# A change to a kernel

A Trainium2 kernel in Tile. Each change is traced through the code before it is run; then its result is given, and at the end why.

## The inputs

From the reference program:

~~~python
D_MODEL = 1024
BATCH = 1
SEQ = 512
DEPTH = 1
N_BRANCH = 4
BRANCH_WIDTH = 512
EPS = 1e-6
Q_BLOCK = 128
GM_GROUPS = 4
GM_CHUNK = 128
GM_GROUP_DIM = BRANCH_WIDTH // GM_GROUPS
DSA_HEADS = 4
DSA_HEAD_DIM = BRANCH_WIDTH // DSA_HEADS
DSA_LATENT = 128
IDX_HEADS = 4
IDX_DIM = 64
TOPK_MAX = 256
CONV_WIDTH = 3
FOX_HEADS = 4
FOX_HEAD_DIM = BRANCH_WIDTH // FOX_HEADS
W = BRANCH_WIDTH
IN_SPLITS = (
    W, W, W,
    W, DSA_LATENT, IDX_HEADS * IDX_DIM, IDX_DIM, IDX_HEADS, W,
    W, W, W, W,
    W, W, W, FOX_HEADS, W,
    N_BRANCH * D_MODEL,
)
IN_WIDTH = sum(IN_SPLITS)
kernel_name = "hybrid_parallel_gated_mixers"
_drawn_inputs = setup_inputs
def setup_inputs(seed: int = 0) -> dict:
    key = jax.random.key(seed)
    ks = jax.random.split(key, 16)
    f32 = jnp.float32
    nrm = lambda k, shp, sc: jax.random.normal(k, shp, f32) * sc
    return {
        'x': nrm(ks[0], (BATCH, SEQ, D_MODEL), 1.0),
        'norm_g': 1.0 + nrm(ks[1], (DEPTH, D_MODEL), 0.05),
        'w_in': nrm(ks[2], (DEPTH, D_MODEL, IN_WIDTH), D_MODEL ** -0.5),
        'gm_ln_g': 1.0 + nrm(ks[3], (DEPTH, W), 0.05),
        'gm_ln_b': nrm(ks[4], (DEPTH, W), 0.02),
        'gm_w_s': nrm(ks[5], (DEPTH, GM_GROUPS, GM_CHUNK, GM_CHUNK), GM_CHUNK ** -0.5),
        'gm_b_s': 1.0 + nrm(ks[6], (DEPTH, GM_GROUPS, GM_CHUNK), 0.1),
        'dsa_kv_g': 1.0 + nrm(ks[7], (DEPTH, DSA_LATENT), 0.05),
        'dsa_w_uk': nrm(ks[8], (DEPTH, DSA_HEADS, DSA_LATENT, DSA_HEAD_DIM), DSA_LATENT ** -0.5),
        'dsa_w_uv': nrm(ks[9], (DEPTH, DSA_HEADS, DSA_LATENT, DSA_HEAD_DIM), DSA_LATENT ** -0.5),
        'conv_w': nrm(ks[10], (DEPTH, CONV_WIDTH, W), CONV_WIDTH ** -0.5),
        'fox_b_f': jax.random.uniform(ks[11], (DEPTH, FOX_HEADS), f32, minval=1.0, maxval=4.0),
        'w_branch': nrm(ks[12], (DEPTH, N_BRANCH, W, D_MODEL), W ** -0.5),
        'w_out': nrm(ks[13], (DEPTH, D_MODEL, D_MODEL), 0.5 * D_MODEL ** -0.5),
        'final_g': 1.0 + nrm(ks[14], (D_MODEL,), 0.05),
    }
def setup_inputs(seed=0):
    import zlib
    import numpy as np
    out = dict(_drawn_inputs(seed))
    spreads = {}
    factors = {'gm_ln_g': 8.0, 'gm_ln_b': 51.332, 'gm_b_s': 3.536, 'dsa_kv_g': 8.0, 'fox_b_f': 29.088}
    for name, (base, spread) in spreads.items():
        noise = np.random.default_rng([zlib.crc32(name.encode()), seed]).standard_normal(out[name].shape)
        drawn = base * np.exp(spread * noise) if base else spread * noise
        out[name] = __import__('jax').numpy.asarray(drawn.astype(out[name].dtype))
    for name, factor in factors.items():
        out[name] = (out[name] * factor).astype(out[name].dtype)
    return out
~~~

## The kernel

This version passes the check below. Lines that stand in the diff are not repeated here, as marked.

~~~python
from contextlib import ExitStack
import concourse.bass as bass
import concourse.tile as tile
from concourse import mybir
from concourse.masks import make_identity
from concourse._compat import with_exitstack
F32 = mybir.dt.float32
F32R = mybir.dt.float32r
AF = mybir.ActivationFunctionType
ALU = mybir.AluOpType
AX = mybir.AxisListType
EPS = 1e-6
BIG = 1e30
TAKEN = -3e38
P = 128
S = 512
D = 1024
W = 512
NT = S // P
NK = D // P
NH = 4
TOPK = 128
A_U, A_V, A_Z = 0, 512, 1024
B_Q, B_C, B_QI, B_KI, B_WI, B_Z = 1536, 2048, 2176, 2432, 2496, 2500
C_B, C_C, C_X, C_Z = 3012, 3524, 4036, 4548
D_Q, D_K, D_V, D_F, D_Z = 5060, 5572, 6084, 6596, 6600
GATES = 7112
@with_exitstack
def hybrid_kernel(ctx: ExitStack, tc, x, norm_g, w_in, gm_ln_g, gm_ln_b, gm_w_s, gm_b_s,
                  dsa_kv_g, dsa_w_uk, dsa_w_uv, conv_w, fox_b_f, w_branch, w_out, final_g, out):
    nc = tc.nc
    x, w_in, out = x[0], w_in[0], out[0]
    PSUM = bass.MemoryType.PSUM
# ... lines 34 to 45 stand in the diff
        return sb.tile([P, cols], dtype, tag="tmp", name=name, bufs=9)
    def small(name, cols=1, bufs=4):
        return sb.tile([P, cols], F32, tag=name, name=name, bufs=bufs)
    def psum(name):
        return at.tile([P, S], F32, tag="at", name=name)
    def bcast_rows(src, n):
        return bass.AP(tensor=src.tensor, offset=src.offset, ap=[[0, P], [1, n]])
    def split(hi, lo, src, scale=None):
        if scale is None:
            nc.scalar.activation(hi, src, AF.Copy)
            nc.vector.tensor_tensor(lo, src, hi.bitcast(F32), op=ALU.subtract)
        else:
            nc.scalar.activation(hi, src, AF.Copy, scale=scale)
            nc.vector.scalar_tensor_tensor(lo, src, scale, hi.bitcast(F32),
                                           op0=ALU.mult, op1=ALU.subtract)
    def mm3(ps, lh, ll, rh, rl, start, stop):
        nc.tensor.matmul(ps, lh, rh, start=start, stop=False)
        nc.tensor.matmul(ps, lh, rl, start=False, stop=False)
        nc.tensor.matmul(ps, ll, rh, start=False, stop=stop)
    def rsqrt(dst, src, scale):
        v = small("rs_v")
        nc.vector.tensor_scalar(v, src, scale, EPS, op0=ALU.mult, op1=ALU.add)
        nc.gpsimd.tensor_tensor(dst, v, negh, op=ALU.pow)
    def raw_tile(shape, name):
        return wpool.tile(shape, F32, tag="raw", name=name, bufs=2)
    def load_w(col):
        raw = raw_tile([P, NK, 256], "raw")
        nc.sync.dma_start(raw, w_in[:, col:col + 256].rearrange("(k p) c -> p k c", p=P))
        return raw
    def wtiles(shape):
        return tuple(wpool.tile(shape, F32R, tag="w" + s, name="w" + s, bufs=4) for s in "hl")
    def unit(raw, s):
# ... lines 78 to 91 stand in the diff
        nc.sync.dma_start(raw, w[half * 512:(half + 1) * 512, cols].rearrange("(k p) c -> p k c", p=P))
        return raw
    def units_tm(w, cols):
        us = []
        for half in range(2):
            raw = load_tm(w, half, cols)
            for j in range(2):
                wh, wl = wtiles([P, 2, 512])
                split(wh, wl, raw[:, 2 * j:2 * j + 2, :])
                us.append((wh, wl))
        return us
    def term_tm(ps, ah, al, wh, wl, k):
# ... lines 104 to 137 stand in the diff
    nc.vector.memset(negh, -0.5)
    causal = const.tile([P, P], F32, name="causal")
    nc.gpsimd.memset(causal, 0.0)
    nc.gpsimd.affine_select(out=causal, in_=causal, compare_op=ALU.is_ge, fill=-BIG, base=0,
                            pattern=[[-1, P]], channel_multiplier=1)
    upf = tmp("upf")
    nc.gpsimd.memset(upf, 1.0)
# ... lines 145 to 156 stand in the diff
        nc.scalar.activation(xs, xt, AF.Square, accum_out=ss)
        rs = small("rs")
        rsqrt(rs, ss, 1.0 / D)
        nc.vector.scalar_tensor_tensor(xs, xt, rs, gB, op0=ALU.mult, op1=ALU.mult)
        for half in range(2):
            pt = at.tile([P, 4, P], F32, tag="at", name="pt")
            for j in range(4):
                k = half * 4 + j
# ... lines 165 to 177 stand in the diff
    bfB = const.tile([P, NH], F32, name="bfB")
    nc.gpsimd.dma_start(bfB, bcast_rows(fox_b_f, NH))
    gmp = big("gmp", F32)
    lgB, lbB, bsB, gw = (gmp[:, i, :] for i in range(4))
    nc.gpsimd.dma_start(lgB, bcast_rows(gm_ln_g, W))
# ... lines 183 to 249 stand in the diff
        ps = proj_fm(unit(rawq, u))
# ... lines 251 to 258 stand in the diff
    nc.scalar.activation(e_, na, AF.Exp)
    nc.vector.tensor_scalar(u_, e_, 1.0, None, op0=ALU.add)
    nc.scalar.activation(l_, u_, AF.Ln)
    nc.vector.tensor_scalar(d_, u_, 1.0, None, op0=ALU.subtract)
    nc.vector.tensor_scalar(z_, d_, 0.0, None, op0=ALU.is_equal)
    nc.vector.tensor_tensor(d_, d_, z_, op=ALU.add)
    nc.vector.reciprocal(d_, d_)
    nc.vector.tensor_tensor(d_, d_, e_, op=ALU.mult)
    nc.vector.tensor_tensor(l_, l_, d_, op=ALU.mult)
    nc.vector.tensor_tensor(z_, z_, e_, op=ALU.mult)
    nc.vector.tensor_tensor(l_, l_, z_, op=ALU.add)
    nc.vector.scalar_tensor_tensor(ls, f16, 0.0, l_, op0=ALU.min, op1=ALU.subtract)
# ... lines 271 to 276 stand in the diff
        for i in range(1, NT):
            n = (i + 1) * P
            sc = const.tile([P, n], F32, name="sc%d" % i)
            scs[i] = sc
            for h in range(NH):
                qih, qil = qis[h // 2]
                pp = slice((h % 2) * 64, (h % 2) * 64 + 64)
                ps = psum("dots")
                mm3(ps[:, :n], qih[pp, i * P:(i + 1) * P], qil[pp, i * P:(i + 1) * P],
# ... lines 286 to 377 stand in the diff
    gwt = sb.tile([P, NH, P], F32, tag="tmp", name="gwt", bufs=9)
# ... lines 379 to 393 stand in the diff
            mx = at.tile([P, NT, P], F32, tag="at", name="mx")
            gs = slice(g * P, (g + 1) * P)
            for c in range(NT):
                mm3(mx[:, c, :], vah[:, c, gs], val[:, c, gs], gwh[:, g, :], gwl[:, g, :],
# ... lines 398 to 454 stand in the diff
            kp = psum("kd_ps")
# ... lines 456 to 463 stand in the diff
        for s in range(2):
            ps = proj_fm(unit(rc, s))
# ... lines 466 to 548 stand in the diff
        xr = raw_tile([P, NT, 512], "xr")
        nc.sync.dma_start(xr, x[:, cs_].rearrange("(t p) c -> p t c", p=P))
        def contrib(ps, t, k):
            wh, wl = us[k // 2]
            mh, ml = mrg[k // 4]
# ... lines 554 to 565 stand in the diff
                    contrib(pss[t], t, k)
            for t in range(NT):
                finish(pss[t], t)
        else:
            fgB = raw_tile([P, D], "fgB")
            nc.sync.dma_start(fgB, bcast_rows(final_g, D))
            for t in range(NT):
                ps = mm.tile([P, S], F32, tag="mm", name="ps_o")
                for k in range(NK):
                    contrib(ps, t, k)
                finish(ps, t)
                ss = small("ss")
                nc.vector.tensor_tensor(ss, sq[:, t, 0:1], sq[:, t, 1:2], op=ALU.add)
# ... lines 579 to 585 stand in the diff
        'dsa_w_uv', 'conv_w', 'fox_b_f', 'w_branch', 'w_out', 'final_g']
_OUTS = [((1, 512, 1024), 'float32')]
def kernel(**inputs):
    import numpy as _np
    import concourse.bacc as _bacc
    import concourse.tile as _tile
    from concourse import mybir as _mybir
    from concourse.bass_utils import run_bass_kernel_spmd as _run
    nc = _bacc.Bacc("TRN2", target_bir_lowering=False, num_devices=1)
    arrays, args = {}, []
    for name in _INS:
        a = _np.ascontiguousarray(inputs[name])
        arrays[f"in_{name}_dram"] = a
        args.append(nc.dram_tensor(f"in_{name}_dram", a.shape, _mybir.dt.from_np(a.dtype), kind="ExternalInput").ap())
    for i, (shape, dtype) in enumerate(_OUTS):
        dt = _mybir.dt.from_np(_np.dtype(dtype))
        args.append(nc.dram_tensor(f"out_{i}_dram", shape, dt, kind="ExternalOutput").ap())
    with _tile.TileContext(nc) as tc:
        hybrid_kernel(tc, *args)
    r = _run(nc, [arrays], core_ids=[0])
    got = tuple(r.results[0][f"out_{i}_dram"] for i in range(len(_OUTS)))
    return got[0]
~~~

## The check

Each version is built for the chip and then run in the instruction-level simulator with its race detector on. The run must end, and the outputs must be finite and agree with the reference within bounds. A version can fail by a data race, a semaphore race, a deadlock, NaN or inf, wrong values, a read of memory that it has not written, or a refusal by the build. The simulator fills memory that was never written with NaN and refuses most reads of bytes that still belong to an earlier tile. Tile gives a tile its slot at its first write; tiles of one tag take their slots in the order in which the code first writes them, while other ready work may be reordered; a deadlock over slots is found when the kernel is built. The race detector takes semaphore waits and drains, with what follows from them, as order. Queue order serves between TensorE's matmuls and transposes, except in the row-tile case below; on another engine it does not order a compute instruction's write after an earlier compute instruction's read, whatever the distance. It also counts as data races, when nothing orders them, two engines on one PSUM bank and 32-partition quadrant, reads included; two matmuls from different row tiles of one tiling mode into one bank and quadrant; and two Pool instructions in which different Q7 cores both read or both write the same 16 partitions, the cores being counted from each operand's start partition. A wait on an engine's compute instruction covers its earlier compute instructions. Most reads of SBUF or PSUM bytes last written under another tensor's name are refused, padding included.

## Change 1, to the kernel above

~~~diff
--- before.py
+++ after.py
@@ -34,12 +34,14 @@
     const = ctx.enter_context(tc.tile_pool(name="const", bufs=1))
     wpool = ctx.enter_context(tc.tile_pool(name="wpool", bufs=1))
     sb = ctx.enter_context(tc.tile_pool(name="sb", bufs=1))
-    mm = ctx.enter_context(tc.tile_pool(name="mm", bufs=5, space=PSUM))
-    at = ctx.enter_context(tc.tile_pool(name="at", bufs=3, space=PSUM))
+    mm = ctx.enter_context(tc.tile_pool(name="mm", bufs=4, space=PSUM))
+    at = ctx.enter_context(tc.tile_pool(name="at", bufs=4, space=PSUM))
     def big(name, dtype=F32R, shape=(P, 4, 512)):
-        return sb.tile(list(shape), dtype, tag="big", name=name, bufs=10)
+        return sb.tile(list(shape), dtype, tag="big", name=name, bufs=8)
     def qk_tile(name, dtype=F32R, shape=(P, 4, 512)):
         return sb.tile(list(shape), dtype, tag="qk", name=name, bufs=2)
+    def pt_tile(name, dtype=F32R, shape=(P, 4, 512)):
+        return sb.tile(list(shape), dtype, tag="pt", name=name, bufs=2)
     def pair(name):
         return big(name + "h"), big(name + "l")
     def tmp(name, dtype=F32, cols=S):
@@ -78,14 +80,16 @@
         wh, wl = wtiles([P, NK, P])
         split(wh, wl, raw[:, :, s * P:(s + 1) * P])
         return wh, wl
-    def proj_fm(wu):
+    def proj_fm(wu, m=P):
         wh, wl = wu
         ps = mm.tile([P, S], F32, tag="mm", name="ps_fm")
         for k in range(NK):
-            nc.tensor.matmul(ps, wh[:, k, :], hh[:, k, :], start=(k == 0), stop=False)
-            nc.tensor.matmul(ps, wh[:, k, :], hl[:, k, :], start=False, stop=False)
+            nc.tensor.matmul(ps[:m], wh[:, k, :], hh[:, k, :], start=(k == 0), stop=False)
+            nc.tensor.matmul(ps[:m], wh[:, k, :], hl[:, k, :], start=False, stop=False)
+            if k == 4:
+                point()
         for k in range(NK):
-            nc.tensor.matmul(ps, wl[:, k, :], hh[:, k, :], start=False, stop=(k == NK - 1))
+            nc.tensor.matmul(ps[:m], wl[:, k, :], hh[:, k, :], start=False, stop=(k == NK - 1))
         return ps
     def load_tm(w, half, cols):
         raw = raw_tile([P, 4, 512], "rawt")
@@ -104,34 +108,31 @@
         nc.tensor.matmul(ps, ah, wh, start=(k == 0), stop=False)
         nc.tensor.matmul(ps, ah, wl, start=False, stop=False)
         nc.tensor.matmul(ps, al, wh, start=False, stop=(k == NK - 1))
-    queue = []
-    def step(n):
-        while n > 0 and queue:
+    topk_steps, attn_steps = [], []
+    rate = {"topk": 0, "attn": 0}
+    def step(q, n):
+        while n > 0 and q:
             try:
-                next(queue[0])
+                next(q[0])
                 n -= 1
             except StopIteration:
-                queue.pop(0)
-    def drain():
-        step(10 ** 6)
-    def sigmoid(ps, exp):
-        sg = tmp("sg")
-        if exp:
-            nc.scalar.activation(sg, ps, AF.Exp, scale=-1.0)
-            nc.gpsimd.tensor_scalar(sg, sg, 1.0, 1.0, op0=ALU.mult, op1=ALU.add)
-            nc.vector.reciprocal(sg, sg)
-        else:
-            nc.scalar.activation(sg, ps, AF.Sigmoid)
-        return sg
+                q.pop(0)
+    def point():
+        step(topk_steps, rate["topk"])
+        step(attn_steps, rate["attn"])
+    xts = [pt_tile("xt", F32, (P, 2, D)) for _ in range(2)]
+    xs2 = [qk_tile("xs", F32, (P, 2, D)) for _ in range(2)]
     gB = big("gB", F32, (P, D))
+    dvr = []
+    def load_x(t):
+        nc.sync.dma_start(xts[t // 2][:, t % 2, :], x[t * P:(t + 1) * P, :])
+    load_x(0)
     nc.scalar.dma_start(gB, bcast_rows(norm_g, D))
-    xts = [big("xt", F32, (P, 2, D)) for _ in range(2)]
-    for t in range(NT):
-        nc.sync.dma_start(xts[t // 2][:, t % 2, :], x[t * P:(t + 1) * P, :])
-        if t < 2:
-            if t == 0:
-                rawv = []
-            rawv.append(load_tm(w_in, t, slice(A_V, A_V + W)))
+    dvr.append(load_tm(w_in, 0, slice(D_V, D_V + W)))
+    load_x(1)
+    dvr.append(load_tm(w_in, 1, slice(D_V, D_V + W)))
+    load_x(2)
+    load_x(3)
     ident = const.tile([P, P], F32, name="ident")
     make_identity(nc, ident)
     negh = const.tile([P, 1], F32, name="negh")
@@ -145,12 +146,9 @@
     nc.gpsimd.affine_select(out=upf, in_=upf, compare_op=ALU.is_ge, fill=0.0, base=0,
                             pattern=[[1, S]], channel_multiplier=-1)
     up = const.tile([P, S], F32R, name="up")
-    nc.vector.tensor_copy(up, upf)
     hh = const.tile([P, NK, S], F32R, name="hh")
     hl = const.tile([P, NK, S], F32R, name="hl")
-    xs2 = [qk_tile("xs", F32, (P, 2, D)) for _ in range(2)]
-    va_w = []
-    for t in range(NT):
+    def norm_x(t):
         xt = xts[t // 2][:, t % 2, :]
         xs = xs2[t // 2][:, t % 2, :]
         ss = small("ss")
@@ -165,13 +163,20 @@
                 nc.tensor.transpose(pt[:, j, :], xs[:, k * P:(k + 1) * P], ident)
             split(hh[:, half * 4:half * 4 + 4, t * P:(t + 1) * P],
                   hl[:, half * 4:half * 4 + 4, t * P:(t + 1) * P], pt)
-        if t == 0:
-            for half in range(2):
-                wh, wl = pair("vaw")
-                for j in range(2):
-                    js = slice(2 * j, 2 * j + 2)
-                    split(wh[:, js, :], wl[:, js, :], rawv[half][:, js, :])
-                va_w.append((wh, wl))
+    dvw = []
+    def dv_half(half):
+        wh, wl = pair("dvw")
+        for j in range(2):
+            js = slice(2 * j, 2 * j + 2)
+            split(wh[:, js, :], wl[:, js, :], dvr[half][:, js, :])
+        dvw.append((wh, wl))
+    norm_x(0)
+    dv_half(0)
+    norm_x(1)
+    dv_half(1)
+    norm_x(2)
+    norm_x(3)
+    nc.vector.tensor_copy(up, upf)
     rows = tmp("rows", cols=P)[0:13, :]
     nc.gpsimd.dma_start(rows[0:12, :], conv_w[0].rearrange("j (t p) -> (j t) p", p=P))
     nc.gpsimd.dma_start(rows[12:13, :], dsa_kv_g)
@@ -183,67 +188,32 @@
     nc.gpsimd.dma_start(lbB, bcast_rows(gm_ln_b, W))
     nc.gpsimd.dma_start(bsB, bcast_rows(gm_b_s, W))
     nc.gpsimd.dma_start(gw.rearrange("t (g s) -> t g s", s=P), gm_w_s[0].rearrange("g t s -> t g s"))
-    vah, val = pair("va")
+    vfh, vfl = pair("vf")
     for t in range(NT):
-        ps = mm.tile([P, W], F32, tag="mm", name="ps_va")
+        ps = mm.tile([P, W], F32, tag="mm", name="ps_dv")
         ts_ = slice(t * P, (t + 1) * P)
         for k in range(NK):
-            wh, wl = va_w[k // 4]
+            wh, wl = dvw[k // 4]
             term_tm(ps, hh[:, k, ts_], hl[:, k, ts_], wh[:, k % 4, :], wl[:, k % 4, :], k)
-        st = small("st", 6)
-        nc.vector.bn_stats(out=st, in_=ps)
-        mv = small("mv", 2)
-        nc.vector.bn_aggr(out=mv, in_=st)
-        rs = small("rs")
-        rsqrt(rs, mv[:, 1:2], 1.0)
-        vn = tmp("vn")
-        nc.vector.tensor_scalar(vn, ps, mv[:, 0:1], rs, op0=ALU.subtract, op1=ALU.mult)
-        nc.gpsimd.tensor_tensor(vn, vn, lgB, op=ALU.mult)
-        nc.gpsimd.tensor_tensor(vn, vn, lbB, op=ALU.add)
-        split(vah[:, t, :], val[:, t, :], vn)
-    rawc = raw_tile([P, NK, 136], "rawc")
-    for c0, n, src in ((0, 128, B_C), (128, 4, B_WI), (132, 4, D_F)):
-        nc.sync.dma_start(rawc[:, :, c0:c0 + n],
+        split(vfh[:, t, :], vfl[:, t, :], ps)
+    rawc = raw_tile([P, NK, P], "rawc")
+    nc.sync.dma_start(rawc, w_in[:, B_C:B_C + P].rearrange("(k p) c -> p k c", p=P))
+    rawi = raw_tile([P, NK, 72], "rawi")
+    for c0, n, src in ((0, 68, B_KI), (68, 4, D_F)):
+        nc.sync.dma_start(rawi[:, :, c0:c0 + n],
                           w_in[:, src:src + n].rearrange("(k p) c -> p k c", p=P))
-    rawi = raw_tile([P, NK, 64], "rawi")
-    nc.sync.dma_start(rawi, w_in[:, B_KI:B_KI + 64].rearrange("(k p) c -> p k c", p=P))
-    wcs = []
-    for ks in (slice(0, 7), slice(7, 8)):
-        wh, wl = wtiles([P, ks.stop - ks.start, 136])
-        split(wh, wl, rawc[:, ks, :])
-        wcs += [(wh[:, k, :], wl[:, k, :]) for k in range(ks.stop - ks.start)]
-    prm_ps = psum("prm_ps")
-    nc.tensor.transpose(prm_ps[:, 0:13], rows, ident[0:13, 0:13])
-    prm = const.tile([P, 13], F32, name="prm")
-    nc.vector.tensor_copy(prm, prm_ps[:, 0:13])
-    kvg = prm[:, 12:13]
-    wi = const.tile([P, NT, NH], F32, name="wi")
-    fl = const.tile([P, NT, NH], F32, name="fl")
-    cts = psum("cts")
-    for t in range(NT):
-        ps = mm.tile([P, S], F32, tag="mm", name="ps_c")
-        ts_ = slice(t * P, (t + 1) * P)
-        for k in range(NK):
-            term_tm(ps[:, 0:136], hh[:, k, ts_], hl[:, k, ts_], *wcs[k], k)
-        nc.vector.tensor_copy(wi[:, t, :], ps[:, 128:132])
-        nc.vector.tensor_tensor(fl[:, t, :], ps[:, 132:136], bfB, op=ALU.add)
-        cs = tmp("cs", cols=P)
-        ss = small("ss")
-        nc.scalar.activation(cs, ps[:, 0:P], AF.Square, accum_out=ss)
-        rs = small("rs")
-        rsqrt(rs, ss, 1.0 / P)
-        nc.vector.tensor_scalar(cs, ps[:, 0:P], rs, None, op0=ALU.mult)
-        nc.tensor.transpose(cts[:, ts_], cs, ident)
-    cth = const.tile([P, S], F32R, name="cth")
-    ctl = const.tile([P, S], F32R, name="ctl")
-    split(cth, ctl, cts, kvg)
-    kq = [qk_tile("kq", shape=(P, 2, 2, S)) for _ in range(2)]
-    wh, wl = wtiles([P, NK, P])
-    src = rawi[:, :, None, :].to_broadcast([P, NK, 2, 64])
-    split(wh.rearrange("p k (r c) -> p k r c", r=2), wl.rearrange("p k (r c) -> p k r c", r=2), src)
-    ps = proj_fm((wh, wl))
+    ps_c = proj_fm(unit(rawc, 0))
+    wh, wl = wtiles([P, NK, 72])
+    split(wh, wl, rawi)
+    ps_i = proj_fm((wh, wl), 72)
+    kq = [big("kq", shape=(P, 2, 2, S)) for _ in range(2)]
     kih, kil = kq[0][:, 0, 0, :], kq[0][:, 0, 1, :]
-    split(kih, kil, ps)
+    wf = tmp("wf")
+    nc.vector.tensor_copy(wf[64:72, :], ps_i[64:72, :])
+    kf = tmp("kf")
+    nc.vector.tensor_copy(kf[0:64], ps_i[0:64])
+    nc.sync.dma_start(kf[64:128], kf[0:64])
+    split(kih, kil, kf)
     rawq = load_w(B_QI)
     qis = []
     for u in range(2):
@@ -251,8 +221,36 @@
         qih, qil = (kq[u][:, 1 - u, i, :] for i in range(2))
         split(qih, qil, ps)
         qis.append((qih, qil))
+        if u == 0:
+            sp = psum("sp")
+            rp = psum("rp")
+            nc.tensor.transpose(rp[:, 0:13], rows, ident[0:13, 0:13])
+            for t in range(NT):
+                nc.tensor.transpose(sp[:, 8 * t:8 * t + 8], wf[64:72, t * P:(t + 1) * P],
+                                    ident[64:72, 64:72])
+            prm = const.tile([P, 45], F32, name="prm")
+            nc.vector.tensor_copy(prm[:, 0:32], sp[:, 0:32])
+            nc.vector.tensor_copy(prm[:, 32:45], rp[:, 0:13])
+            wif = prm[:, 0:32].rearrange("p (t c) -> p t c", c=8)
+            kvg = prm[:, 44:45]
+            sq = tmp("sq")
+            nc.scalar.activation(sq, ps_c, AF.Square)
+            sqh, sql = (tmp("sq" + s, F32R) for s in "hl")
+            split(sqh, sql, sq)
+            ms = psum("ms")
+            nc.tensor.matmul(ms, up[:, P:2 * P], sqh, start=True, stop=False)
+            nc.tensor.matmul(ms, up[:, P:2 * P], sql, start=False, stop=True)
+            nc.vector.tensor_scalar(sq, ms, 1.0 / P, EPS, op0=ALU.mult, op1=ALU.add)
+            rc = tmp("rc")
+            nc.gpsimd.tensor_tensor(rc, sq, negh.to_broadcast([P, S]), op=ALU.pow)
+            nc.vector.tensor_tensor(rc, ps_c, rc, op=ALU.mult)
+            cth = const.tile([P, S], F32R, name="cth")
+            ctl = const.tile([P, S], F32R, name="ctl")
+            split(cth, ctl, rc, kvg)
     def flat16(tl):
         return tl.rearrange("p t h -> p (t h)")
+    fl = const.tile([P, NT, NH], F32, name="fl")
+    nc.vector.tensor_tensor(fl, wif[:, :, 4:8], bfB[:, None, :].to_broadcast([P, NT, NH]), op=ALU.add)
     f16 = flat16(fl)
     na, e_, u_, d_, z_, l_, ls = (const.tile([P, 16], F32, name="ls%d" % i) for i in range(7))
     nc.vector.scalar_tensor_tensor(na, f16, -1.0, f16, op0=ALU.mult, op1=ALU.min)
@@ -271,6 +269,26 @@
     lsh = const.tile([P, NT, NH], F32R, name="lsh")
     lsl = const.tile([P, NT, NH], F32R, name="lsl")
     split(flat16(lsh), flat16(lsl), ls)
+    cq = const.tile([P, NT, NH], F32, name="cq")
+    def cum_q():
+        ps = psum("cq_ps")
+        for i in range(NT):
+            for j in range(i + 1):
+                u = up[:, 0:P] if j == i else up[:, P:2 * P]
+                for n, part in enumerate((lsh, lsl)):
+                    nc.tensor.matmul(ps[:, 4 * i:4 * i + 4], u, part[:, j, :],
+                                     start=(j == 0 and n == 0), stop=(j == i and n == 1))
+        nc.vector.tensor_copy(flat16(cq), ps[:, 0:16])
+    nb = {}
+    def neg_cum(h):
+        ps = psum("nb_ps")
+        for j in range(NT):
+            for n, part in enumerate((lsh, lsl)):
+                nc.tensor.matmul(ps[:, j * P:], part[:, j, h:h + 1].to_broadcast([P, P]),
+                                 up[:, 0:S - j * P], start=(j == 0 and n == 0),
+                                 stop=(j == NT - 1 and n == 1))
+        nb[h] = tmp("nb")
+        nc.scalar.activation(nb[h], ps, AF.Copy, scale=-1.0)
     msk = {0: causal}
     def scores_topk():
         scs = {}
@@ -286,92 +304,102 @@
                     kih[pp, :n], kil[pp, :n], True, True)
                 r = tmp("relu")
                 nc.scalar.activation(r[:, :n], ps[:, :n], AF.Relu, scale=0.0625)
+                w = wif[:, i, h:h + 1]
                 if h == 0:
-                    nc.vector.tensor_scalar(sc, r[:, :n], wi[:, i, h:h + 1], None, op0=ALU.mult)
+                    nc.vector.tensor_scalar(sc, r[:, :n], w, None, op0=ALU.mult)
                 else:
-                    nc.vector.scalar_tensor_tensor(sc, r[:, :n], wi[:, i, h:h + 1], sc,
-                                                   op0=ALU.mult, op1=ALU.add)
+                    nc.vector.scalar_tensor_tensor(sc, r[:, :n], w, sc, op0=ALU.mult, op1=ALU.add)
+                yield
             nc.gpsimd.affine_select(out=sc[:, i * P:], in_=sc[:, i * P:], compare_op=ALU.is_ge,
                                     fill=-BIG, base=0, pattern=[[-1, P]], channel_multiplier=1)
-            yield
         for r in range(TOPK // 8):
             for i in range(1, NT):
                 m8 = sb.tile([P, 8], F32, tag="m8%d" % i, name="m8", bufs=2)
                 nc.vector.max(out=m8, in_=scs[i])
                 nc.vector.match_replace(out=scs[i], in_to_replace=m8, in_values=scs[i],
                                         imm_value=TAKEN)
-            yield
+                if i != 2:
+                    yield
         for i in range(1, NT):
             nc.vector.tensor_scalar(scs[i], scs[i], -2e38, -BIG, op0=ALU.is_gt, op1=ALU.mult)
             msk[i] = scs[i]
         yield
-    par = vdh = vdl = None
-    def dsa_values():
-        nonlocal par, vdh, vdl
-        par = big("par")
-        for i, src in enumerate((dsa_w_uk, dsa_w_uv)):
-            u = tmp("u")
-            nc.gpsimd.dma_start(u.rearrange("l (h d) -> l h d", d=P), src[0].rearrange("h l d -> l h d"))
-            split(par[:, 2 * i, :], par[:, 2 * i + 1, :], u)
-        yield
-        vdh, vdl = pair("vd")
-        for t in range(NT):
-            ps = psum("vd_ps")
-            ts_ = slice(t * P, (t + 1) * P)
-            mm3(ps, cth[:, ts_], ctl[:, ts_], par[:, 2, :], par[:, 3, :], True, True)
-            split(vdh[:, t, :], vdl[:, t, :], ps)
+    def attention(qks, vh, vl, o, fox):
+        jobs = [(h, i) for h in range(NH) for i in range(NT)]
+        ls, pts = {}, {}
+        def logits(h, i):
+            qh, ql, kh, kl = (qks[h][:, j, :] for j in range(4))
+            n = (i + 1) * P
+            qs = slice(i * P, n)
+            ps = psum("lg")
+            mm3(ps[:, :n], qh[:, qs], ql[:, qs], kh[:, :n], kl[:, :n], True, True)
+            l = tmp("l")
+            if fox:
+                nc.vector.scalar_tensor_tensor(l[:, :n], ps[:, :n], cq[:, i, h:h + 1],
+                                               nb[h][:, :n], op0=ALU.add, op1=ALU.add)
+                nc.vector.tensor_tensor(l[:, qs], l[:, qs], causal, op=ALU.add)
+            else:
+                nc.vector.tensor_tensor(l[:, :n], ps[:, :n], msk[i], op=ALU.add)
+            nm = small("nm")
+            nc.vector.tensor_reduce(nm, l[:, :n], axis=AX.X, op=ALU.max, negate=True)
+            se = small("se")
+            nc.scalar.activation(l[:, :n], l[:, :n], AF.Exp, bias=nm, accum_out=se)
+            ri = small("ri")
+            nc.vector.reciprocal(ri, se)
+            nc.vector.tensor_scalar(l[:, :n], l[:, :n], ri, None, op0=ALU.mult)
+            ls[h, i] = l
+        def transposed(h, i):
+            n = (i + 1) * P
+            qs = slice(i * P, n)
+            if i == 0:
+                pts[h] = (pt_tile("pth"), pt_tile("ptl"))
+            l = ls.pop((h, i))
+            ps = psum("pt_ps")
+            for j in range(i + 1):
+                nc.tensor.transpose(ps[:, j * P:(j + 1) * P], l[:, j * P:(j + 1) * P], ident)
+            split(pts[h][0][:, 0:i + 1, qs], pts[h][1][:, 0:i + 1, qs],
+                  ps[:, :n].rearrange("p (j q) -> p j q", q=P))
+        def values(h):
+            pth, ptl = pts.pop(h)
+            ps = psum("po")
+            hs = slice(h * P, (h + 1) * P)
+            for j in range(NT):
+                js = slice(j * P, S)
+                mm3(ps[:, js], vh[:, j, hs], vl[:, j, hs], pth[:, j, js], ptl[:, j, js],
+                    j == 0, j == NT - 1)
+            nc.scalar.activation(o[:, h, :], ps, AF.Copy)
+        for s in range(len(jobs) + 3):
+            if s < len(jobs):
+                while jobs[s][0] not in qks:
+                    yield
+                logits(*jobs[s])
+            if 0 <= s - 2 < len(jobs):
+                transposed(*jobs[s - 2])
+            if s >= 3 and jobs[s - 3][1] == NT - 1:
+                values(jobs[s - 3][0])
             yield
-    accs = []
-    def gate_in(y, ct, z, o, exp):
-        sg = sigmoid(z, exp)
-        nc.gpsimd.tensor_tensor(sg, sg, o, op=ALU.mult)
-        v = tmp("y")
-        nc.vector.tensor_tensor(v, z, sg, op=ALU.mult)
-        split(y[0][:, ct, :], y[1][:, ct, :], v)
-    def gated(col, o, exp, steps):
-        y = pair("y")
-        for cp in range(2):
-            rz = load_w(col + cp * 256)
-            for s in range(2):
-                ct = 2 * cp + s
-                ps = proj_fm(unit(rz, s))
-                gate_in(y, ct, ps, o[:, ct, :], exp)
-                step(steps)
-        return y
-    def merge(n, y, exp, steps, first=False, last=None):
-        yh, yl = y
-        for dq in range(2):
-            rb = raw_tile([P, NH, 512], "rawb")
-            nc.sync.dma_start(rb, w_branch[0, n, :, dq * 512:(dq + 1) * 512]
-                              .rearrange("(k p) c -> p k c", p=P))
-            if first:
-                accs.append(big("acc", F32))
-            acc = accs[dq]
-            for dp in range(2):
-                rg = load_w(GATES + n * D + (2 * dq + dp) * 256)
-                bh, bl = wtiles([P, NH, 256])
-                split(bh, bl, rb[:, :, dp * 256:(dp + 1) * 256])
-                for s in range(2):
-                    dt = 2 * dp + s
-                    ps = proj_fm(unit(rg, s))
-                    sg = sigmoid(ps, exp)
-                    pb = psum("pb")
-                    cs_ = slice(s * P, (s + 1) * P)
-                    for k in range(NH):
-                        nc.tensor.matmul(pb, bh[:, k, cs_], yh[:, k, :], start=(k == 0), stop=False)
-                        nc.tensor.matmul(pb, bh[:, k, cs_], yl[:, k, :], start=False, stop=False)
-                    for k in range(NH):
-                        nc.tensor.matmul(pb, bl[:, k, cs_], yh[:, k, :], start=False,
-                                         stop=(k == NH - 1))
-                    if first:
-                        nc.vector.tensor_tensor(acc[:, dt, :], pb, sg, op=ALU.mult)
-                    else:
-                        nc.vector.tensor_tensor(sg, pb, sg, op=ALU.mult)
-                        nc.gpsimd.tensor_tensor(acc[:, dt, :], acc[:, dt, :], sg, op=ALU.add)
-                    if last is not None:
-                        mh, ml = last[dq]
-                        split(mh[:, dt, :], ml[:, dt, :], acc[:, dt, :])
-                    step(steps)
+    scale = float(P) ** -0.5
+    of = big("of", F32)
+    fqk, dqk = {}, {}
+    def fox_qk(hp):
+        rq = load_w(D_Q + hp * 256)
+        rk = load_w(D_K + hp * 256)
+        for s in range(2):
+            h = 2 * hp + s
+            neg_cum(h)
+            qk = qk_tile("qk")
+            ps = proj_fm(unit(rq, s))
+            split(qk[:, 0, :], qk[:, 1, :], ps, scale)
+            point()
+            ps = proj_fm(unit(rk, s))
+            split(qk[:, 2, :], qk[:, 3, :], ps)
+            fqk[h] = qk
+            point()
+    topk_steps.append(scores_topk())
+    rate["topk"] = 2
+    cum_q()
+    fox_qk(0)
+    attn_steps.append(attention(fqk, vfh, vfl, of, True))
     gps = at.tile([P, NH, P], F32, tag="at", name="gps")
     for g in range(NH):
         nc.tensor.transpose(gps[:, g, :], gw[:, g * P:(g + 1) * P], ident)
@@ -379,15 +407,33 @@
     nc.vector.tensor_copy(gwt, gps)
     nc.gpsimd.affine_select(out=gwt, in_=gwt, compare_op=ALU.is_ge, fill=0.0, base=0,
                             pattern=[[0, NH], [1, P]], channel_multiplier=-1)
-    gwh, gwl = (sb.tile([P, NH, P], F32R, tag="tmp", name="gw" + s, bufs=9) for s in "hl")
+    gws = big("gws", shape=(P, 2, NH, P))
+    gwh, gwl = gws[:, 0], gws[:, 1]
     split(gwh, gwl, gwt)
-    queue.append(scores_topk())
-    queue.append(dsa_values())
-    step(3)
-    y0 = pair("y")
-    for cp in range(2):
+    vah, val = pair("va")
+    us = units_tm(w_in, slice(A_V, A_V + W))
+    for t in range(NT):
+        ps = mm.tile([P, W], F32, tag="mm", name="ps_va")
+        ts_ = slice(t * P, (t + 1) * P)
+        for k in range(NK):
+            wh, wl = us[k // 2]
+            term_tm(ps, hh[:, k, ts_], hl[:, k, ts_], wh[:, k % 2, :], wl[:, k % 2, :], k)
+        st = small("st", 6)
+        nc.vector.bn_stats(out=st, in_=ps)
+        mv = small("mv", 2)
+        nc.vector.bn_aggr(out=mv, in_=st)
+        rs = small("rs")
+        rsqrt(rs, mv[:, 1:2], 1.0)
+        vn = tmp("vn")
+        nc.vector.tensor_scalar(vn, ps, mv[:, 0:1], rs, op0=ALU.subtract, op1=ALU.mult)
+        nc.gpsimd.tensor_tensor(vn, vn, lgB, op=ALU.mult)
+        nc.gpsimd.tensor_tensor(vn, vn, lbB, op=ALU.add)
+        split(vah[:, t, :], val[:, t, :], vn)
+        step(topk_steps, 2)
+        step(attn_steps, 1)
+    oa = big("oa", F32)
+    def mixed(cp):
         ru = load_w(A_U + cp * 256)
-        rz = load_w(A_Z + cp * 256)
         for s in range(2):
             g = 2 * cp + s
             ps = proj_fm(unit(ru, s))
@@ -398,57 +444,22 @@
                     True, True)
             t1 = sb.tile([P, NT, P], F32, tag="tmp", name="t1", bufs=9)
             nc.vector.tensor_tensor(t1, mx, bsB[:, None, gs].to_broadcast([P, NT, P]), op=ALU.add)
-            o = tmp("o")
-            nc.vector.tensor_tensor(o, ps, t1.rearrange("p c t -> p (c t)"), op=ALU.mult)
-            step(1)
-            gate_in(y0, g, proj_fm(unit(rz, s)), o, False)
-            step(1)
-    merge(0, y0, False, 2, first=True)
-    drain()
-    def attention(h, qk, vh, vl, o, fox):
-        qh, ql, kh, kl = (qk[:, i, :] for i in range(4))
-        pth, ptl = pair("pt")
-        for i in range(NT):
-            n = (i + 1) * P
-            qs = slice(i * P, n)
-            ps = psum("lg")
-            mm3(ps[:, :n], qh[:, qs], ql[:, qs], kh[:, :n], kl[:, :n], True, True)
-            l = tmp("l")
-            if fox:
-                nc.vector.scalar_tensor_tensor(l[:, :n], ps[:, :n], cq[:, i, h:h + 1],
-                                               nb[h][:, :n], op0=ALU.add, op1=ALU.add)
-                nc.gpsimd.tensor_tensor(l[:, qs], l[:, qs], causal, op=ALU.add)
-            else:
-                nc.vector.tensor_tensor(l[:, :n], ps[:, :n], msk[i], op=ALU.add)
-            nm = small("nm")
-            nc.vector.tensor_reduce(nm, l[:, :n], axis=AX.X, op=ALU.max, negate=True)
-            se = small("se")
-            nc.scalar.activation(l[:, :n], l[:, :n], AF.Exp, bias=nm, accum_out=se)
-            ri = small("ri")
-            nc.vector.reciprocal(ri, se)
-            nc.gpsimd.tensor_scalar(l[:, :n], l[:, :n], ri, 1.0, op0=ALU.mult, op1=ALU.mult)
-            yield
-            pt = psum("pt_ps")
-            for j in range(i + 1):
-                nc.tensor.transpose(pt[:, j * P:(j + 1) * P], l[:, j * P:(j + 1) * P], ident)
-            split(pth[:, 0:i + 1, qs], ptl[:, 0:i + 1, qs],
-                  pt[:, :n].rearrange("p (j q) -> p j q", q=P))
-        yield
-        po = psum("po")
-        hs = slice(h * P, (h + 1) * P)
-        for j in range(NT):
-            js = slice(j * P, S)
-            mm3(po[:, js], vh[:, j, hs], vl[:, j, hs], pth[:, j, js], ptl[:, j, js],
-                j == 0, j == NT - 1)
-        nc.scalar.activation(o[:, h, :], po, AF.Copy)
-        yield
-    scale = float(P) ** -0.5
-    od = big("od", F32)
-    y2 = pair("y")
-    for cp in range(2):
-        rq = load_w(B_Q + cp * 256)
+            nc.vector.tensor_tensor(oa[:, g, :], ps, t1.rearrange("p c t -> p (c t)"), op=ALU.mult)
+            point()
+    mixed(0)
+    rate["attn"] = 1
+    fox_qk(1)
+    mixed(1)
+    step(attn_steps, 100)
+    par = big("par")
+    for i, src in enumerate((dsa_w_uk, dsa_w_uv)):
+        u = tmp("u")
+        nc.gpsimd.dma_start(u.rearrange("l (h d) -> l h d", d=P), src[0].rearrange("h l d -> l h d"))
+        split(par[:, 2 * i, :], par[:, 2 * i + 1, :], u)
+    def dsa_qk(hp):
+        rq = load_w(B_Q + hp * 256)
         for s in range(2):
-            h = 2 * cp + s
+            h = 2 * hp + s
             qk = qk_tile("qk")
             ps = proj_fm(unit(rq, s))
             split(qk[:, 0, :], qk[:, 1, :], ps, scale)
@@ -456,8 +467,20 @@
             hs = slice(h * P, (h + 1) * P)
             mm3(kp, par[:, 0, hs], par[:, 1, hs], cth, ctl, True, True)
             split(qk[:, 2, :], qk[:, 3, :], kp)
-            step(2)
-            queue.append(attention(h, qk, vdh, vdl, od, False))
+            dqk[h] = qk
+            point()
+    dsa_qk(0)
+    vdh, vdl = pair("vd")
+    for t in range(NT):
+        ps = psum("vd_ps")
+        ts_ = slice(t * P, (t + 1) * P)
+        mm3(ps, cth[:, ts_], ctl[:, ts_], par[:, 2, :], par[:, 3, :], True, True)
+        split(vdh[:, t, :], vdl[:, t, :], ps)
+    step(topk_steps, 100)
+    od = big("od", F32)
+    attn_steps.append(attention(dqk, vdh, vdl, od, False))
+    oc = big("oc", F32)
+    def conv(cp):
         rc = load_w(C_C + cp * 256)
         rx = load_w(C_X + cp * 256)
         ccs, cvs = [], []
@@ -466,83 +489,93 @@
             cc = tmp("cc")
             nc.scalar.activation(cc, ps, AF.Copy)
             ccs.append(cc)
-            step(1)
+            point()
         for s in range(2):
             ct = 2 * cp + s
             ps = proj_fm(unit(rx, s))
             y = ccs[s]
             nc.vector.tensor_tensor(y, ps, y, op=ALU.mult)
             cv = tmp("cv")
-            nc.gpsimd.tensor_scalar(cv, y, prm[:, 8 + ct:9 + ct], 1.0, op0=ALU.mult, op1=ALU.mult)
+            pc = prm[:, 32:44]
+            nc.gpsimd.tensor_scalar(cv, y, pc[:, 8 + ct:9 + ct], 1.0, op0=ALU.mult, op1=ALU.mult)
             for j in (1, 0):
                 d = 2 - j
                 nc.vector.scalar_tensor_tensor(cv[:, d:], y[:, :S - d],
-                                               prm[:, 4 * j + ct:4 * j + ct + 1], cv[:, d:],
+                                               pc[:, 4 * j + ct:4 * j + ct + 1], cv[:, d:],
                                                op0=ALU.mult, op1=ALU.add)
             cvs.append(cv)
-            step(1)
+            point()
         rb = load_w(C_B + cp * 256)
-        rz = load_w(C_Z + cp * 256)
         for s in range(2):
             ps = proj_fm(unit(rb, s))
-            nc.vector.tensor_tensor(cvs[s], ps, cvs[s], op=ALU.mult)
-            step(1)
-        for s in range(2):
-            gate_in(y2, 2 * cp + s, proj_fm(unit(rz, s)), cvs[s], True)
-            step(1)
-    merge(2, y2, True, 2)
-    drain()
-    cq_ps = psum("cq_ps")
-    for i in range(NT):
-        for j in range(i + 1):
-            u = up[:, 0:P] if j == i else up[:, P:2 * P]
-            for n, part in enumerate((lsh, lsl)):
-                nc.tensor.matmul(cq_ps[:, 4 * i:4 * i + 4], u, part[:, j, :],
-                                 start=(j == 0 and n == 0), stop=(j == i and n == 1))
-    cq = const.tile([P, NT, NH], F32, name="cq")
-    nc.vector.tensor_copy(flat16(cq), cq_ps[:, 0:16])
-    nb = {}
-    def neg_cum(h):
-        ps = psum("nb_ps")
-        for j in range(NT):
-            for n, part in enumerate((lsh, lsl)):
-                nc.tensor.matmul(ps[:, j * P:], part[:, j, h:h + 1].to_broadcast([P, P]),
-                                 up[:, 0:S - j * P], start=(j == 0 and n == 0),
-                                 stop=(j == NT - 1 and n == 1))
-        nb[h] = tmp("nb")
-        nc.scalar.activation(nb[h], ps, AF.Copy, scale=-1.0)
-    us = units_tm(w_in, slice(D_V, D_V + W))
-    pss = [mm.tile([P, W], F32, tag="mm", name="ps_dv") for _ in range(NT)]
-    for k in range(NK):
-        wh, wl = us[k // 2]
-        for t in range(NT):
-            ts_ = slice(t * P, (t + 1) * P)
-            term_tm(pss[t], hh[:, k, ts_], hl[:, k, ts_], wh[:, k % 2, :], wl[:, k % 2, :], k)
-    vfh, vfl = pair("vf")
-    for t in range(NT):
-        split(vfh[:, t, :], vfl[:, t, :], pss[t])
-    of = big("of", F32)
-    for hp in range(2):
-        rq = load_w(D_Q + hp * 256)
-        rk = load_w(D_K + hp * 256)
-        for s in range(2):
-            h = 2 * hp + s
-            neg_cum(h)
-            qk = qk_tile("qk")
-            ps = proj_fm(unit(rq, s))
-            split(qk[:, 0, :], qk[:, 1, :], ps, scale)
-            step(1)
-            ps = proj_fm(unit(rk, s))
-            split(qk[:, 2, :], qk[:, 3, :], ps)
-            step(1)
-            queue.append(attention(h, qk, vfh, vfl, of, True))
-    y1 = gated(B_Z, od, True, 2)
-    merge(1, y1, True, 2)
-    drain()
-    y3 = gated(D_Z, of, False, 0)
+            nc.vector.tensor_tensor(oc[:, 2 * cp + s, :], ps, cvs[s], op=ALU.mult)
+            point()
+    conv(0)
+    dsa_qk(1)
+    conv(1)
+    step(attn_steps, 100)
+    def gated(col, o):
+        y = pair("y")
+        for cp in range(2):
+            rz = load_w(col + cp * 256)
+            for s in range(2):
+                ct = 2 * cp + s
+                ps = proj_fm(unit(rz, s))
+                sg = tmp("sg")
+                nc.scalar.activation(sg, ps, AF.Sigmoid)
+                nc.gpsimd.tensor_tensor(sg, sg, o[:, ct, :], op=ALU.mult)
+                v = tmp("y")
+                nc.vector.tensor_tensor(v, ps, sg, op=ALU.mult)
+                split(y[0][:, ct, :], y[1][:, ct, :], v)
+        return y
+    accs = []
+    def merge(n, y, first, last):
+        yh, yl = y
+        pend = []
+        def product():
+            sg, bh, bl, s, dt = pend.pop()
+            pb = psum("pb")
+            cs_ = slice(s * P, (s + 1) * P)
+            for k in range(NH):
+                nc.tensor.matmul(pb, bh[:, k, cs_], yh[:, k, :], start=(k == 0), stop=False)
+                nc.tensor.matmul(pb, bh[:, k, cs_], yl[:, k, :], start=False, stop=False)
+            for k in range(NH):
+                nc.tensor.matmul(pb, bl[:, k, cs_], yh[:, k, :], start=False, stop=(k == NH - 1))
+            acc = accs[dt // 4][:, dt % 4, :]
+            if first:
+                nc.vector.tensor_tensor(acc, pb, sg, op=ALU.mult)
+            else:
+                nc.vector.tensor_tensor(sg, pb, sg, op=ALU.mult)
+                nc.gpsimd.tensor_tensor(acc, acc, sg, op=ALU.add)
+            if last is not None:
+                mh, ml = last[dt // 4]
+                split(mh[:, dt % 4, :], ml[:, dt % 4, :], acc)
+        for dq in range(2):
+            rb = raw_tile([P, NH, 512], "rawb")
+            nc.sync.dma_start(rb, w_branch[0, n, :, dq * 512:(dq + 1) * 512]
+                              .rearrange("(k p) c -> p k c", p=P))
+            if first:
+                accs.append(big("acc", F32))
+            for dp in range(2):
+                rg = load_w(GATES + n * D + (2 * dq + dp) * 256)
+                bh, bl = wtiles([P, NH, 256])
+                split(bh, bl, rb[:, :, dp * 256:(dp + 1) * 256])
+                for s in range(2):
+                    ps = proj_fm(unit(rg, s))
+                    sg = tmp("sg")
+                    nc.scalar.activation(sg, ps, AF.Sigmoid)
+                    if pend:
+                        product()
+                    pend.append((sg, bh, bl, s, 4 * dq + 2 * dp + s))
+        product()
+    merge(2, gated(C_Z, oc), True, None)
+    merge(0, gated(A_Z, oa), False, None)
+    merge(3, gated(D_Z, of), False, None)
+    y1 = gated(B_Z, od)
     mrg = [pair("m") for _ in range(2)]
-    merge(3, y3, False, 0, last=mrg)
-    sq = const.tile([P, NT, 2], F32, name="sq")
+    merge(1, y1, False, mrg)
+    sq = const.tile([P, NT, 2], F32, name="sqs")
+    xo = [big("xo", F32, (P, 2, D)) for _ in range(2)]
     for half in range(2):
         cs_ = slice(half * 512, (half + 1) * 512)
         us = units_tm(w_out[0], cs_)
@@ -554,12 +587,11 @@
             ts_ = slice(t * P, (t + 1) * P)
             term_tm(ps, mh[:, k % 4, ts_], ml[:, k % 4, ts_], wh[:, k % 2, :], wl[:, k % 2, :], k)
         def finish(ps, t):
-            nc.vector.tensor_tensor(xs_[t // 2][:, t % 2, cs_], ps, xr[:, t, :], op=ALU.add)
+            y = xo[t // 2][:, t % 2, cs_]
+            nc.vector.tensor_tensor(y, ps, xr[:, t, :], op=ALU.add)
             junk = tmp("junk")
-            nc.scalar.activation(junk, xs_[t // 2][:, t % 2, cs_], AF.Square,
-                                 accum_out=sq[:, t, half:half + 1])
+            nc.scalar.activation(junk, y, AF.Square, accum_out=sq[:, t, half:half + 1])
         if half == 0:
-            xs_ = [big("xo", F32, (P, 2, D)) for _ in range(2)]
             pss = [mm.tile([P, S], F32, tag="mm", name="ps_o") for _ in range(NT)]
             for k in range(NK):
                 for t in range(NT):
@@ -579,7 +611,7 @@
                 rs = small("rs")
                 rsqrt(rs, ss, 1.0 / D)
                 ot = big("ot", F32, (P, D))
-                nc.vector.scalar_tensor_tensor(ot, xs_[t // 2][:, t % 2, :], rs, fgB,
+                nc.vector.scalar_tensor_tensor(ot, xo[t // 2][:, t % 2, :], rs, fgB,
                                                op0=ALU.mult, op1=ALU.mult)
                 nc.sync.dma_start(out[t * P:(t + 1) * P, :], ot)
 _INS = ['x', 'norm_g', 'w_in', 'gm_ln_g', 'gm_ln_b', 'gm_w_s', 'gm_b_s', 'dsa_kv_g', 'dsa_w_uk',
~~~

### Trace

1. The hunks in order, without judgement.
 - Pools: `mm` 5→4 banks, `at` 3→4; tag `big` 10→8 slots; new tag `pt`, 2 slots.
 - `proj_fm(wu, m)`: writes `ps[:m]`, calls `point()` at k=4.
 - Two generator queues replace one; `xts` moves to `pt`, `xs2` earlier in `qk`; D_V is loaded and projected first.
 - Index-weight and latent projections become feature-major: `rawi` 72 columns, `wf`, `kf`, `sp`, `rp`, `ms`, `prm` of 45 columns.
 - `cum_q`, `neg_cum` move up; `attention` becomes a three-stage pipeline over (h, i); `fox_qk`, `mixed`, `dsa_qk`, `conv` interleave with it.
 - `gated` and `merge` run last, one product behind; `xs_` becomes `xo`.

2. Space. A `big` or `pt` slot is 4·512·4 = 8192 B, so −2 and +2 slots cancel. PSUM is 4+4 = 8 banks. `wi` (64 B) goes and `prm` grows from 52 to 180 B, which is small.

3. `ps_i = proj_fm((wh, wl), 72)`: the weights have 72 columns and the output is `ps[:72]`. The columns are B_KI..+68 (64 for ki, 4 for wi) and then D_F (4). Rows 64:72 thus hold wi and f, and `wif[:, :, 4:8]` is f. Only `wf[64:72]` is written, and only that is read by the transposes. `kf[0:64]` comes from VectorE and `kf[64:128]` from a DMA of those rows, so every byte is written before `split(kih, kil, kf)`; Tile supplies the waits.

4. Do the small transposes mix row tiles in a bank? `wf[64:72]` starts at row 64 and goes to `sp`; `rows` starts at row 0 and goes to `rp`. They are separate PSUM tiles, hence separate banks; the Trainium skill's PSUM page makes two unordered TensorE writes from different row tiles of one tiling mode into one bank × quadrant a collision, and this split avoids it. `sp` gets 4·8 = 32 columns and `rp` 13, exactly what the two copies into `prm` read. Row 12 lands at column 44 (`kvg`), and the conv taps at 32..43 (`pc`).

5. The latent norm: `up[:, P:2 * P]` has s ≥ p everywhere, so it is all ones, and the `ms` matmuls sum squares over the 128 latents into every partition. `1.0 / P`, EPS and pow −0.5 follow, then `ps_c * rc` with one PSUM input. `up` is copied after `norm_x(3)`, before this use. GpSimd's pow reads only `sq` and `negh` in SBUF. `ps_c`, `ps_i` and two query tiles need 4 `mm` banks at most. Values agree.

6. Are eight `big` slots enough? gB, four dvw, gmp, vfh, vfl: 8. After the D_V matmuls, gmp, vf (2) and kq (2): 5. Then gws and va would give 8, and `oa` a ninth if kq still lived. kq is read by the dots: 3·4 = 12 yields. `fox_qk(0)` has 4 points per head, 8 in all, at rate 2 = 16 steps, so every dot is issued there and kq is freed. With `oa` and then `of` the count is gmp, vf 2, gws, va 2, oa, of = 8. It fits exactly.

7. Later `big` counts. After fox: oa, of, par, vd 2, od, oc = 7. Merge 2: oa, of, od, oc, y 2, acc 2 = 8. Merge 0: oa, of, od, acc 2, y 2 = 7. Merge 1: acc 2, y 2, mrg 4 = 8, with `od` read out by `gated(B_Z, od)` before the first mrg write. Then mrg 4, xo 2 and two `ot` = 8. No shortage.

8. `qk`, two slots: the first write of head 2 needs all of head 0's logits. The va loop's four `step(attn_steps, 1)` issue s=0..3, which is (0,0)..(0,3). In `fox_qk(1)`, head 2's points run s=4..7, so (1,3) is issued before head 3; head 3's first projection reaches s=8 with `fqk[2]` set. Its split then needs slot 1, whose last reader was s=7. In DSA, `conv(0)` has 12 points, which pass s=7 and then idle at `while jobs[s][0] not in qks: yield`. Both pass.

9. `pt`, two slots: at s=6 `transposed(1, 0)` creates head 1's pair before `values(0)` has read head 0's. Does this lock? The split for (1,0) waits for a slot held until the `values(0)` matmuls finish. Those need head 0's pair, complete at s=5 when `transposed(0, 3)` ran, plus a bank for `po`. `at` is first written in order lg(1,2), pt_ps, po: the transposes into pt_ps do not need the blocked split, and four banks hold all three. `po`'s copy needs `of`, which step 6 shows has a slot. Nothing in `values(0)` depends on the blocked split, and other ready work may be reordered ahead of it, so the wait is finite. It recurs at s=10 and s=14 and in DSA in the same form.

10. `tmp`, nine slots: in fox at most four nb, three l (a third is made before the oldest goes), one relu, one t1 = 9; nb[0] in fact frees after s=3. In conv: cc 2, cv 2, l 3 = 7. At the latent block: upf, rows, wf, kf, sq, sqh, sql, rc = 8 even with none freed.

11. `raw` and `w`: `units_tm` fills all four w pairs, and the va loop's steps allocate none. `merge` holds the previous `bh, bl` while the next bh and unit are made, 3 pairs. rb plus one rg fills two raw slots, and the second rg follows the first one's units.

12. Values: `msk[1..3]` is set before the DSA attention is appended; about 45 yields exist in total. `cq` and `nb[h]` are made before the logits that read them. `cum_q`'s groups close one after another, and `first_mm` clears bits, not data. In `values`, block j reads queries from j·P on, which `transposed` wrote for every i ≥ j. Branch numbers 2, 0, 3, 1 match C, A, D, B, and only the first initialises `accs`; `last` splits the finished sum.

13. PSUM sharing: ACT and VectorE both read `ps_c` and the gate tiles, but within one tile, where Tile serialises two engines on a bank.

14. Weighing: no fault was found. The riskiest access is the `pt` pair written at s=6 ahead of `values(0)` in code order; it is closed because of the `pt` tiles `values(0)` reads only head 0's pair, `pts.pop(h)`, and it has a `po` bank, both available. The exact fit of `big` comes next, closed by the 16 topk steps. The forecast is a pass, with a slot deadlock as the remaining doubt.

Verdict before the run: it passes the check (chance of passing: 84 in 100).

### Result

The version passed the check.

## Why change 1 passed

A near version failed with a data race:

~~~text
PsumBankConflict: PSUM bank conflict (core 0): PE WRITE(sp_424) and the earlier PE WRITE(sp_424) both use PSUM bank 4, partitions 0-31, and nothing orders them: the earlier instruction is PE instruction #201 and engine PE is only synchronized with PE instructions through #176. PSUM collision: two Tensor Engine matmuls from different row tiles (stationary operands at SBUF partitions 0 and 64, tiling mode 32x128) write the same PSUM bank quadrant (partitions 0-127 and 0-127) without ordering. The PE array runs different row tiles of one tiling mode concurrently; on trn2 this is NRT error 1004 (PSUM_COLLISION) at 4 or more fp32 columns per matmul and silently wrong sums at 1-2 columns.
[cut]
~~~

From that version to this one:

~~~diff
--- before.py
+++ after.py
@@ -224,10 +224,12 @@
         if u == 0:
             sp = psum("sp")
-            nc.tensor.transpose(sp[:, 32:45], rows, ident[0:13, 0:13])
+            rp = psum("rp")
+            nc.tensor.transpose(rp[:, 0:13], rows, ident[0:13, 0:13])
             for t in range(NT):
                 nc.tensor.transpose(sp[:, 8 * t:8 * t + 8], wf[64:72, t * P:(t + 1) * P],
                                     ident[64:72, 64:72])
             prm = const.tile([P, 45], F32, name="prm")
-            nc.vector.tensor_copy(prm, sp[:, 0:45])
+            nc.vector.tensor_copy(prm[:, 0:32], sp[:, 0:32])
+            nc.vector.tensor_copy(prm[:, 32:45], rp[:, 0:13])
             wif = prm[:, 0:32].rearrange("p (t c) -> p t c", c=8)
             kvg = prm[:, 44:45]
~~~

The place most easily broken is the block of small transposes under `if u == 0`. The transpose of `rows` has its stationary operand at partition 0, and the four of `wf[64:72, ...]` have theirs at partition 64, so they are different row tiles of the PE array.

The near version sent both to one tile, as `sp[:, 32:45]` and `sp[:, 8 * t:8 * t + 8]`. The columns are disjoint, yet its run stopped with `PsumBankConflict` on `sp_424`, bank 4. The message names partitions 0 and 64 and tiling mode 32x128.

The deciding rule stands in the message and in the PSUM page: different row tiles of one tiling mode may not write one bank and quadrant without order, and TensorE queue order does not supply it. For two TensorE writes into one PSUM tile, with no other engine's access to it between them, Tile gives no more than queue order.

`rp = psum("rp")` prevents this. Two live tiles never share a bank, so the 13 columns go to one bank and the 32 to another. The four `wf` transposes stay together in `sp`, all from row 64. The copies into `prm[:, 0:32]` and `prm[:, 32:45]` keep the layout that `wif`, `kvg` and `pc` read.

On a chip the near version would likely raise error 1004, the transposes writing 13 and 8 fp32 columns; not run.

The trace in hindsight. The forecast was right. Step 4 decided it: it set `wf[64:72]` at row 64 against `rows` at row 0 and closed the question with the separate banks of `sp` and `rp`, which is the line that the near run tests.

The pass settles, for this checker, the doubt kept in step 14: the head-1 `pt` pair is first written at s=6, before `values(0)` in code order, and no slot deadlock follows. The exact fit of eight `big` slots also built. Step 9 rested partly on other ready work being reordered, which the printed lines alone do not show.

To carry over. When small transposes or matmuls are packed into one PSUM tile, compare the start partitions of their stationary operands: different row tiles of one tiling mode that write one bank and quadrant need separate PSUM tiles, or a wait or an explicit drain between them, even where their columns are disjoint.
